# A change to a kernel

A Trainium2 kernel in raw Bass. Each change is traced through the code before it is run; then its result is given, and at the end why.

## The inputs

From the reference program:

~~~python
D_MODEL = 2048
BATCH = 1
SEQ = 256
DEPTH = 1
POOL_WIDTH = 1024
POOL_GROUPS = 4
POOL_WINDOWS = (2, 4, 8, 16)
POOL_GROUP_DIM = POOL_WIDTH // POOL_GROUPS
CONF_WIDTH = 1024
CONF_KERNEL = 31
SCONV_WIDTH = 1024
SCONV_KERNEL = 3
N_BRANCH = 3
OFF_POOL = POOL_WIDTH
OFF_CONF = OFF_POOL + 2 * CONF_WIDTH
OFF_SCONV = OFF_CONF + 3 * SCONV_WIDTH
D_IN = OFF_SCONV + N_BRANCH * D_MODEL
D_FF = 5504
FFN_KERNEL = 3
EPS = 1e-6
DEPTH_2 = 2
GRID_W = 64
CTX_LEN = 256
HD = 64
H_A = 8
D_A = H_A * HD
H_B = 12
HKV_B = 4
D_B = H_B * HD
KV_B = HKV_B * HD
H_C = 6
NOPE_C = 128
ROPE_DIM = 64
QK_C = NOPE_C + ROPE_DIM
V_C = 128
D_C = H_C * V_C
Q_LORA = 768
KV_LORA = 512
D_MIX = D_A + D_B + D_C
N_IN = 3 * D_A + D_B + 2 * KV_B + Q_LORA + KV_LORA + ROPE_DIM + D_MIX
NA_ROWS = 8
NA_COLS = 16
SW_WINDOW = 128
SW_BLOCK = 128
Q_BLOCK = 128
ROPE_BASE = 10000.0
ADA_SCALE = 0.5
NEG_INF = -1e30
_drawn_inputs = setup_inputs
def setup_inputs(seed=0):
    out = dict(first_inputs(seed))
    for name, value in second_inputs(seed + 1).items():
        if name != "x":
            out[name + "_2"] = value
    return out
def setup_inputs(seed=0):
    import zlib
    import numpy as np
    out = dict(_drawn_inputs(seed))
    spreads = {}
    factors = {'gate_b': 8.0,
     'pool_scale': 2.673,
     'conf_conv_b': 4.894,
     'conf_ln_g': 3.374,
     'conf_ln_b': 8.0,
     'ctx_2': 3.242,
     'norm_w_2': 8.0,
     'b_ada_2': 8.0,
     'qn_a_2': 8.0,
     'kn_a_2': 8.0,
     'rpb_a_2': 8.0,
     'qn_b_2': 8.0,
     'kn_b_2': 8.0,
     'sink_b_2': 8.0,
     'qa_norm_2': 8.0,
     'kva_norm_2': 8.0,
     'w_qb_2': 4.386,
     'qn_c_2': 8.0,
     'kn_c_2': 8.0}
    for name, (base, spread) in spreads.items():
        noise = np.random.default_rng([zlib.crc32(name.encode()), seed]).standard_normal(out[name].shape)
        drawn = base * np.exp(spread * noise) if base else spread * noise
        out[name] = __import__('jax').numpy.asarray(drawn.astype(out[name].dtype))
    for name, factor in factors.items():
        out[name] = (out[name] * factor).astype(out[name].dtype)
    return out
~~~

## The kernel

This version passes the check below. Parts that the changes do not touch are left out, as marked.

~~~python
from contextlib import ExitStack
import numpy as np
import concourse.bass as bass
from concourse import mybir
F32 = mybir.dt.float32
F32R = mybir.dt.float32r
ALU = mybir.AluOpType
ACT = mybir.ActivationFunctionType
AX_X = mybir.AxisListType.X
P = 128
D = 2048
S = 256
KD = D // P
EPS = 1e-6
SLOTS = 8
HI_SLOTS = 4
QW = 8 * P
BANKS = 4
# ... lines 19 to 25 left out
KB = BR // P
# ... lines 27 to 32 left out
FF_CH = D_FF // P
FF_GROUP = 8
FF_GROUPS = FF_CH // FF_GROUP
FF_REST = FF_CH - FF_GROUPS * FF_GROUP
# ... lines 37 to 49 left out
MOD_FFN = [0, 2, 2, 0, 2, 2, 2, 0, 2, 2, 0, 2, 2, 2, 0, 2] + [0] * LATE + [2, 0] * 5 + [0] * 3
assert len(MOD_FFN) == 2 * FF_GROUP + KD and sum(MOD_FFN) == 32
def weave(quarters, mods, before=0, lags=(0, 1, 2)):
    out, pos, cpos, a, n = [], 0, 0, 0, len(quarters)
# ... lines 54 to 73 left out
FFN_WEAVE = weave([2] * 2 * FF_GROUP + [1] * KD, MOD_FFN, lags=(0, 2, 3))
REST_WEAVE = weave([2] * 2 * FF_REST + [1] * KD, [0] * (2 * FF_REST + KD))
# ... lines 76 to 83 left out
FFN_BLOCKS = sum(MOD_FFN) // 8
# ... lines 85 to 97 left out
Q0, T0 = {}, {}
_q = _t = 0
for _name, _nq, _nt in PHASES:
    Q0[_name], T0[_name] = _q, _t
    _q, _t = _q + _nq, _t + _nt
NQ = _q
def _banks():
    banks, free, last = [], [], {}
    for name, _, nt in PHASES:
        for t in range(nt):
            ts = len(banks)
# ... lines 109 to 115 left out
BANK, FREE = _banks()
# ... lines 117 to 127 left out
        elif name in ("z0", "z1"):
# ... lines 129 to 134 left out
SQ = _converted()
# ... lines 136 to 165 left out
def repeat(eng, count, body, peel=0):
    n = count - peel
    if n > 1:
        with eng.Fori(0, n) as i:
            body(i)
    elif n == 1:
        body(0)
    for i in range(n, count):
        body(i)
# ... lines 175 to 178 left out
def build(nc, stream, xT, ctxT, params, consts, natten, out):
    resid = nc.dram_tensor("resid_dram", (P, KD * 2 * S), F32, kind="Internal").ap()
    KIB = 1024
# ... lines 182 to 202 left out
    hcat = sb("hcat", [KD, 4 * S], F32R, "hcat")
    thirdcat = sb("thirdcat", [KB, 2 * S], F32R, "q")
# ... lines 205 to 232 left out
    hfull = sb("hfull", [2, 2, S], F32, "q", 28 * KIB)
    ln_sum = sb("ln_sum", [2, S], F32, "q", 20 * KIB)
    up = sb("up", [S], F32, "work", 6 * KIB)
# ... lines 236 to 238 left out
    tmp = sb("tmp", [2, 2 * S], F32, "work", 12 * KIB)
# ... lines 240 to 256 left out
    with ExitStack() as ctx:
        psum = ctx.enter_context(nc.psum_tensor("psum", [P, 8, 512], F32))
        def sem(name):
            return ctx.enter_context(nc.semaphore(name))
        raw_in = [sem(f"raw_in{i}") for i in range(SLOTS)]
        hi_ready = sem("hi_ready")
        lo_ready = sem("lo_ready")
        weights_used = sem("weights_used")
        psum_free = sem("psum_free")
# ... lines 266 to 326 left out
        ycat_hi = sem("ycat_hi")
        ycat_lo = sem("ycat_lo")
        spilled = sem("spilled")
        half_done = sem("half_done")
        resid_in = [sem(f"resid_in{i}") for i in range(2)]
        out_done = sem("out_done")
        x_tile = sem("x_tile")
# ... lines 334 to 339 stand in the diff
        h_lo = sem("h_lo")
        ones = cv("ones")
        halves = cv("halves")
        jobs = []
        src_no = cat_no = pair_no = 0
        def job(name, srcs, n, width, scale=(), cat=(), after=None, roped=False, eps=EPS, at_=None, pairs=None):
            nonlocal src_no, cat_no, pair_no
# ... lines 347 to 354 left out
        JOBS_OF = {}
# ... lines 356 to 359 left out
        def rst_of(j, p0=0, p1=P):
            w = jobs[j]["width"]
            if jobs[j]["at"]:
                return jobs[j]["at"][1][p0:p1]
            return cq_rst[p0:p1, 0:w] if jobs[j]["name"] == "cq" else rst[p0:p1, j % 2, 0:w]
# ... lines 365 to 373 left out
        group("norm2", lambda: running("norm2", racc[:, 0, 0:S], 0, rst[:, 0, 0:S]))
        group("hc0", lambda: running("hc0", racc[:, 0, S:2 * S], S, rst[:, 0, S:2 * S], (0, 1)))
# ... lines 376 to 511 left out
        def pair_of(l, kind, c, qt):
            q0 = P * qt
# ... lines 514 to 524 left out
            elif kind == "b":
                t = c // 3
                u.update(qk=[[(qkv[r, c, q0:q0 + P], qkv[r, 6 + t, k0:k0 + nk]) for r in halves_]], v=[P * t, P * t + HD],
                         nv=HD, y=X[:, 4 + c, q0:q0 + P], sink=H_B * l + B_ORDER[2 * c])
# ... lines 529 to 531 left out
            else:
                u.update(qk=[[(cqk[:, 2 * c + a, q0:q0 + P], cqk[:, KN + 2 * c + a, k0:k0 + nk]) for a in range(2)],
                             [(cqk[r, QROPE + c, q0:q0 + P], cqk[r, KR + c, k0:k0 + nk]) for r in halves_]],
                         v=[P * (2 * c), P * (2 * c + 1)], nv=P, y=X[:, 10 + 2 * c:12 + 2 * c, q0:q0 + P])
# ... lines 536 to 550 left out
            z0 = sum(Z_SPLIT[l][:"ab".index(kind) + 1])
            for s, p in at.items():
                assert p < 2 or pairs[PAIRS_OF[f"{kind}{l}"][p - 2]]["c"] + (0 if kind == "a" else 4) < z0 + (s - 2) // 4
            return at
        PIECE = {"pooled": 0, "sconv": 8, "acc": 16, "ffn": 32}
        XT = {"wo": 0, "ffn": KD, "out0": 2 * KD, "out1": 3 * KD + 1}
        RS = {"ln": 0, "wo": KB, "ctx": KB + KD, "ffn": KB + 2 * KD, "out0": KB + 3 * KD}
# ... lines 558 to 563 stand in the diff
        @block.sync
        def _(sp):
            def x_piece(i):
                n = KD // X_PIECES
                sp.dma_start(X[:, n * i:n * i + n, 0:S], xT[:, n * i:n * i + n, :]).then_inc(x_in[i], 16)
            def first(n):
                sp.wait_ge(weights_used, n + 1)
# ... lines 571 to 573 left out
            first(0)
            x_piece(1)
            first(1)
# ... lines 577 to 579 left out
            for n in range(2, 5):
                first(n)
            sp.dma_start(par[:, KD:], params[:, KD:]).then_inc(params_in, 16)
            first(5)
            sp.dma_start(con[:, 2 * P:], consts[:, 2 * P:CO["invcount"]]).then_inc(consts_in, 16)
            sp.dma_start(invcount[:, :], consts[:, CO["invcount"]:]).then_inc(consts_in, 16)
            first(6)
            first(7)
            def load(n0, i):
                for k in range(SLOTS):
                    n = n0 + SLOTS * i + k
                    sp.wait_ge(weights_used, n + 1)
# ... lines 592 to 594 left out
            n = SLOTS
            while n < NQ:
                turns = 0
                while n % SLOTS == 0 and n + SLOTS * (turns + 1) <= NQ and \
                        not any(n + SLOTS * turns + k in CHUNKS for k in range(SLOTS)):
# ... lines 600 to 603 left out
                else:
                    sp.wait_ge(weights_used, n + 1)
                    w = used(n, 0)
                    sp.dma_start(raw[:, n % SLOTS, 0:w], stream[n][:, 0:w]).then_inc(raw_in[n % SLOTS], 16)
# ... lines 608 to 614 left out
        def _(act):
            def hi(c, d=0):
# ... lines 617 to 620 left out
                act.wait_ge(raw_in[slot], 16 * (s // SLOTS + 1) + 16 // SLOTS * d)
                act.wait_ge(weights_used, (SQ[c - HI_SLOTS] + SLOTS if c >= HI_SLOTS else HI_SLOTS + c) + d + 1)
                n = used(s, d)
                act.activation(whi[:, c % HI_SLOTS, 0:n], raw[:, slot, 0:n], ACT.Copy).then_inc(hi_ready, 1)
# ... lines 625 to 659 left out
            def piece(n, nb, cat, k, c0):
                act.wait_ge(piece_ready, n + nb + 1)
                act.activation(pick(cat, k, c0, c0 + S), tmp[:, n % 2, 0:S], ACT.Copy).then_inc(piece_hi, 1)
            def of_tile(func, dst, bank, s, d, no, nb, bias=0.0, width=S, scale=1.0):
                act.wait_ge(weights_used, s + d + SLOTS + 1)
# ... lines 665 to 671 left out
            def pair(j, m):
# ... lines 673 to 681 left out
                act.activation(hcat[:, 2 * m:2 * m + 2, S * c:S * c + S], hfull[:, n % 2, :, :],
                               ACT.Copy).then_inc(h_hi, 1)
# ... lines 684 to 701 left out
            def conf(i):
                for k in range(8):
                    if not (isinstance(i, int) and k + AHEAD < FRONT):
                        hi(C0["conf"] + k + AHEAD, 8 * i)
                    if k % 2 == 1:
                        act.wait_ge(h1_tmp, 4 * i + (k // 2 + 1))
                        act.activation(pick(hcat, 4 * i + k // 2, 0, S), tmp[:, k // 2 % 2, 0:S],
                                       ACT.Copy).then_inc(h1_hi, 1)
# ... lines 710 to 717 left out
            for k in range(16):
                hi(C0["pool"] + k + AHEAD)
                if k % 2 == 1:
                    t = k // 2
                    act.wait_ge(weights_used, Q0["pool"] + k + SLOTS + 1)
                    if t >= 2:
                        act.wait_ge(piece_ready, PIECE["pooled"] + t - 1)
                    act.activation(pool_input(t)[:, PADW:], psum[:, (T0["pool"] + t) % BANKS, 0:S],
                                   ACT.Copy).then_inc(pool_copied, 1)
                    act.drain().then_inc(psum_free, 1)
# ... lines 728 to 742 left out
            for k in range(2):
                hi(C0["mix"] + k + AHEAD)
                act.wait_ge(weights_used, Q0["mix"] + k + SLOTS + 1)
# ... lines 746 to 769 left out
            def ln_at(t):
# ... lines 771 to 776 left out
                elif t == 8:
                    root(JOBS_OF["ln"][0])
                elif t in (10, 11):
# ... lines 780 to 782 left out
                elif t in (12, 13):
                    for k in four:
                        act.wait_ge(ln_ready, KB + k + 1)
                        act.activation(thirdcat[:, k, 0:S], conv[:, k, :], ACT.Copy).then_inc(ln_act, 1)
# ... lines 787 to 789 left out
            def y_hi(l, g):
# ... lines 791 to 795 left out
                act.activation(hcat[:, at:at + b - a, 0:chunks_w(l)], X[:, a:b, 0:chunks_w(l)], ACT.Copy).then_inc(ycat_hi, 1)
# ... lines 797 to 801 left out
            def wo(i):
                for k in range(8):
                    hi(C0["wo"] + k + AHEAD, 8 * i)
                    if k % 2 == 1:
                        t, d = k // 2, 4 * i
                        act.wait_ge(x_tile, XT["wo"] + t + d + 1)
                        act.wait_ge(rsq_used, RS["wo"] + t + d + 1)
                        act.activation(pick(hcat, 4 * i + t, 0, S), pick(X, 4 * i + t, 0, S), ACT.Identity,
# ... lines 810 to 817 stand in the diff
                        no = SIG["ffn"] + c + cb
                        act.wait_ge(gate_ready, c + cb + d + 1)
                        act.wait_ge(sig_used, no + d + 1)
                        act.activation(sig[:, no % 2, :], half[:, c % 2, :], ACT.Sigmoid).then_inc(sig_ready, 1)
                    elif 0 < t <= 2 * n:
                        piece(PIECE["ffn"] + c + cb, d, thirdcat, c, 0)
                    if e["nq"] == 2:
                        hi(c0 + e["cpos"] + 1 + AHEAD, FFN_Q * g)
                    if at_:
                        at_(t)
            def rest_extra(t):
                if t == 0:
                    root(JOBS_OF["norm2"][0])
                if t >= 2 * FF_REST:
                    k = t - 2 * FF_REST
# ... lines 833 to 835 left out
            def ctx_extra(t):
                m = t - 2 * FF_GROUP
                if t == 1:
                    root(JOBS_OF["hc0"][0])
                if m >= 0 and m % 2 == 1:
                    pair(JOBS_OF["hc0"][0], m // 2)
            def finished(k):
                act.wait_ge(x_tile, XT["ffn"] + k + 1)
                act.wait_ge(rsq_used, RS["ffn"] + k + 1)
                square(RS["ffn"] + k, k % 2, 0, [lambda: X[:, k, 0:S]] * 2, [fin_gain[:, k:k + 1], 1.0])
            def last_extra(t):
                if t == 0:
                    act.wait_ge(vector_stage, STAGE["silu_c"])
                    act.activation(fin_gain[:, :], fin_gain[:, :], ACT.Sqrt)
# ... lines 850 to 859 stand in the diff
                first = T0[f"{name}{l}"]
                for u, (s, nq) in enumerate(t[0:2] for t in tiles_):
                    hi(SQ.index(s) + AHEAD)
                    if name == "a" and l and Z_PAIRS + u < KD // 2:
                        pair(JOBS_OF["hc1"][0], Z_PAIRS + u)
                    for_heads(items[u], first, l)
                    if nq == 2:
                        hi(SQ.index(s) + 1 + AHEAD)
                return items[len(tiles_):]
            def for_heads(todo, first, l):
                for it in sorted(todo, key=lambda it: it[0] not in ("sq", "csq")):
                    if it[0] == "fin":
                        root(it[1])
                    elif it[0] == "csq":
# ... lines 874 to 877 left out
                        if C["psum"]:
                            act.wait_ge(weights_used, tiles_of_c[l][C["tile"]][0] + SLOTS + 1)
                        else:
                            act.wait_ge(psum_free, copied(first, C["tile"]))
# ... lines 882 to 884 left out
                    elif it[0] in ("kfin", "qfin"):
                        col_root(l, it[1] + (3 if it[0] == "qfin" else 0))
                    elif it[0] == "vt":
                        n = it[1]
                        act.wait_ge(vt_ready, n + 1)
                        act.activation(vtok[:, :, vts[n][1]:vts[n][1] + P],
                                       psum[:, 7, :].rearrange("p (t c) -> p t c", t=4),
                                       ACT.Copy).then_inc(vt_used, 1)
                    elif it[0] == "cat" and it[2] < len(jobs[it[1]]["cat"]):
                        cat_hi_part(jobs[it[1]], it[2])
                    elif it[0] == "sq":
                        act.wait_ge(psum_free, copied(first, it[4]))
# ... lines 897 to 914 left out
            def transposed(no):
# ... lines 916 to 919 left out
                act.activation(probsT[:, :, 0:nk], psum[:, T_BANK:T_BANK + 2, 0:nk], ACT.Copy).then_inc(pt_ready, 1)
# ... lines 921 to 993 left out
        def _(vec):
# ... lines 995 to 998 left out
            def lo(c, d=0, dc=None):
# ... lines 1000 to 1003 left out
                vec.wait_ge(hi_ready, c + (d if dc is None else dc) + 1)
                n = used(s, d)
                vec.tensor_tensor(wlo[:, slot, 0:n], raw[:, slot, 0:n], whi[:, c % HI_SLOTS, 0:n].bitcast(F32),
                                  ALU.subtract).then_inc(lo_ready, 1)
            def tile_done(s, d):
                vec.wait_ge(weights_used, s + d + SLOTS + 1)
# ... lines 1010 to 1022 left out
            def deviation(j):
# ... lines 1024 to 1026 left out
                vec.tensor_scalar(r, sum_of(j), 1.0 / J["n"], J["eps"], ALU.mult,
                                  ALU.add).then_inc(stat_ready, 1)
# ... lines 1029 to 1054 left out
            def pair(j, m, between=None):
# ... lines 1056 to 1064 left out
                if m:
                    vec.wait_ge(h_hi, n + 2)
                    vec.tensor_tensor(hcat[:, 2 * m - 2:2 * m, 2 * S + S * c:3 * S + S * c], hfull[:, (n - 1) % 2, :, :],
                                      hcat[:, 2 * m - 2:2 * m, S * c:S * c + S].bitcast(F32),
                                      ALU.subtract).then_inc(h_lo, 1)
# ... lines 1070 to 1078 left out
            vec.sem_inc(psum_free, BANKS)
# ... lines 1080 to 1083 left out
            for i in range(X_PIECES):
                n = KD // X_PIECES
                for k in range(n * i, n * i + n):
                    vec.wait_ge(xg_hi, k + 1)
                    vec.scalar_tensor_tensor(hcat[:, k, 3 * S:4 * S], X[:, k, 0:S], pv("norm1_g", k),
                                             hcat[:, k, S:2 * S].bitcast(F32), ALU.mult, ALU.subtract).then_inc(xg_lo, 1)
# ... lines 1090 to 1097 left out
            def conf(i):
                for k in range(8):
                    s, d = Q0["conf"] + k, 8 * i
                    ps = psum[:, (T0["conf"] + k // 2) % BANKS, 0:S]
                    if k % 2 == 1:
                        kk = 4 * i + k // 2
                        vec.wait_ge(h1_hi, 4 * i + (k // 2 + 1))
                        vec.tensor_tensor(pick(hcat, kk, 2 * S, 3 * S), tmp[:, k // 2 % 2, 0:S],
                                          pick(hcat, kk, 0, S).bitcast(F32), ALU.subtract).then_inc(h1_lo, 1)
# ... lines 1107 to 1111 left out
                    elif k % 4 == 1:
                        tile_done(s, d)
                        vec.tensor_tensor(half[:, 1, :], ps, rst_of(norm1), ALU.mult).then_inc(psum_free, 1)
                    else:
                        tile_done(s, d)
                        vec.tensor_tensor(half[:, 0, :], ps, rst_of(norm1), ALU.mult).then_inc(psum_free, 1)
# ... lines 1118 to 1137 left out
            def piece_low(n, cat, k, c0, loff):
                vec.wait_ge(piece_hi, n + 1)
                vec.tensor_tensor(cat[:, k, c0 + loff:c0 + loff + S], tmp[:, n % 2, 0:S], cat[:, k, c0:c0 + S].bitcast(F32),
                                  ALU.subtract).then_inc(piece_lo, 1)
# ... lines 1142 to 1167 left out
            def sconv(i):
                for k in range(24):
# ... lines 1170 to 1177 left out
                    if k % 6 == 3:
# ... lines 1179 to 1181 left out
                        vec.tensor_tensor(half[:, 0, :], psum[:, bank, 0:S], sig[:, no % 2, :],
                                          ALU.mult).then_inc(psum_free, 2)
# ... lines 1184 to 1190 left out
                    if k % 6 == 5:
# ... lines 1192 to 1194 left out
                        vec.tensor_tensor(tmp[:, n % 2, 0:S], psum[:, bank, 0:S], half[:, 1, :],
                                          ALU.mult).then_inc(psum_free, 1)
# ... lines 1197 to 1199 left out
            vec.wait_ge(piece_lo, PIECE["sconv"] + KB - 1 + 2)
            piece_low(PIECE["sconv"] + KB - 1, hcat, KB - 1, S, 2 * S)
            for k in range(2):
                lo(C0["mix"] + k + AHEAD)
                for m in range(4):
                    t = 4 * k + m
                    vec.wait_ge(mixed_hi, t + 1)
                    vec.scalar_tensor_tensor(hcat[:, KB + t, 3 * S:4 * S], psum[:, BANK[T0["mix"] + t], 0:S],
                                             pv("pool_scale", t), hcat[:, KB + t, S:2 * S].bitcast(F32), ALU.mult,
                                             ALU.subtract).then_inc(psum_free, 1)
            vec.drain().then_inc(mixed_lo, 1)
            def branch(name):
                def body(i):
                    for k in range(24):
                        s, d = Q0[name] + k, 24 * i
                        lo(C0[name] + k + AHEAD, d)
                        if k % 3 == 2:
# ... lines 1217 to 1222 left out
                            vec.tensor_tensor(dst, psum[:, (T0[name] + 2 * t + 1) % BANKS, 0:S], sig[:, no % 2, :],
                                              ALU.mult).then_inc(psum_free, 2)
# ... lines 1225 to 1229 left out
                            else:
                                n = PIECE["acc"] + t
                                vec.wait_ge(piece_lo, n + 8 * i + 1)
                                vec.tensor_tensor(tmp[:, n % 2, 0:S], acc, dst, ALU.add).then_inc(piece_ready, 1)
# ... lines 1234 to 1275 left out
            def y_lo(l, g):
# ... lines 1277 to 1279 left out
                vec.tensor_tensor(hcat[:, at:at + b - a, 2 * S:2 * S + w], X[:, a:b, 0:w],
                                  hcat[:, at:at + b - a, 0:w].bitcast(F32), ALU.subtract).then_inc(ycat_lo, 1)
            def mean_squares(l, g):
# ... lines 1283 to 1298 left out
                vec.tensor_tensor(st, own, other, ALU.add).then_inc(col_used, 1)
                fence()
                vec.tensor_scalar(st, st, 1.0 / QK_C, EPS, ALU.mult, ALU.add).then_inc(mean_sq_ready, 1)
# ... lines 1302 to 1319 left out
            def add_up(bank, j):
                xj = pick(X, j, 0, S)
                vec.tensor_tensor(xj, psum[:, bank, 0:S], xj, ALU.add).then_inc(psum_free, 1)
# ... lines 1323 to 1332 left out
            vec.tensor_scalar(fin_gain[:, :], fin_gain[:, :], EPS, None, ALU.add)
            stage("silu_c")
            def wo(i):
                for k in range(8):
                    s, d = Q0["wo"] + k, 8 * i
                    if k % 2 == 0:
                        lo(C0["wo"] + k + AHEAD, d)
# ... lines 1340 to 1342 left out
                    add_to_x((T0["wo"] + k // 2) % BANKS, j)
                    lo(C0["wo"] + k + AHEAD, d)
                    vec.wait_ge(norm2_hi, 4 * i + (k // 2 + 1))
                    vec.scalar_tensor_tensor(pick(hcat, j, 2 * S, 3 * S), pick(X, j, 0, S), pv("norm2_g", j),
                                             pick(hcat, j, 0, S).bitcast(F32), ALU.mult,
                                             ALU.subtract).then_inc(norm2_lo, 1)
            repeat(vec, 4, wo)
# ... lines 1350 to 1354 left out
            def mod_add(e, block0):
                for b in e["add"]:
                    vec.wait_ge(fold_ready, block0 + b + 1)
                    parts = psum[:, 6, :].rearrange("p (j g r) -> p r j g", j=4, r=32)
                    for c in range(2):
                        vec.tensor_reduce(row_sum[:, c, :], parts[:, c, :, :], AX_X, ALU.add)
                    fence()
                    for c in range(2):
# ... lines 1363 to 1369 stand in the diff
                        lo(c0 + e["cpos"] + k + AHEAD, d, FFN_C * g)
                    if at_:
                        at_(t)
                    s = q0 + e["pos"] + e["nq"] - 1
                    tile_done(s, d)
                    if t < 2 * n:
# ... lines 1376 to 1383 stand in the diff
                        axpy(dst[:, 1:S], up[:, 0:S - 1], pv("ffn_w", w0 + 1))
                        fence()
                        axpy(dst[:, 2:S], up[:, 0:S - 2], pv("ffn_w", w0))
                        if v == 0:
                            vec.drain().then_inc(gate_ready, 1)
                        else:
                            no, m = SIG["ffn"] + cb + c, PIECE["ffn"] + cb + c
                            fence()
                            vec.wait_ge(sig_ready, no + cd + 1)
                            gate = half[:, c % 2, :]
                            vec.tensor_tensor(gate, gate, sig[:, no % 2, :], ALU.mult)
                            vec.drain().then_inc(sig_used, 1)
                            vec.wait_ge(piece_lo, m + cd + 1)
                            vec.tensor_tensor(tmp[:, m % 2, 0:S], gate, dst, ALU.mult).then_inc(piece_ready, 1)
                    elif at_ is last_extra:
                        add_to_x((t0 + t) % BANKS, t - 2 * n)
                    else:
                        add_up((t0 + t) % BANKS, t - 2 * n)
                    mod_add(e, FFN_BLOCKS * g + block0)
                    mod_rows(e, s, d)
# ... lines 1404 to 1409 stand in the diff
                    gains(0)
                if t == 1:
                    deviation(JOBS_OF["hc0"][0])
                if m >= 0 and m % 2 == 1:
                    pair(JOBS_OF["hc0"][0], m // 2)
            def last_extra(t):
                if t == 0:
                    pair(JOBS_OF["hc0"][0], KD // 2)
# ... lines 1418 to 1424 stand in the diff
                for u, (s, nq) in enumerate(t[0:2] for t in tiles_):
                    if name == "a" and l and Z_PAIRS + u <= KD // 2:
                        pair(JOBS_OF["hc1"][0], Z_PAIRS + u)
                    if u < len(tiles_) - 1 or name != "c":
                        lo(SQ.index(s) + AHEAD)
                    for_heads(items[u], l)
                    if nq == 2:
                        lo(SQ.index(s) + 1 + AHEAD)
                    w, dst, j = tiles_[u][5:8]
                    tile_done(s + nq - 1, 0)
                    ps = psum[:, BANK[T0[f"{name}{l}"] + u], 0:w]
                    if name == "c" and u >= 23 and (u - 23) % 3 == 0:
                        vec.wait_ge(csq_ready, CSQS * l + 7 + u - 23 + 1)
                        vec.tensor_scalar(dst[:, j, 0:w], ps, pv("qn_cr", l), None, ALU.mult).then_inc(psum_free, 1)
                        vec.drain().then_inc(rope_in, 1)
                    else:
                        vec.tensor_copy(dst[:, j, 0:w], ps).then_inc(psum_free, 1)
# ... lines 1442 to 1444 left out
            def for_heads(todo, l):
                for it in todo:
# ... lines 1447 to 1450 left out
                    elif it[0] == "kpe":
# ... lines 1452 to 1454 left out
                    elif it[0] == "rope":
                        r = it[1]
                        t = tmp[:, r % 2, 0:S]
# ... lines 1458 to 1521 left out
            def z_done(l, z):
# ... lines 1523 to 1525 left out
                vec.scalar_tensor_tensor(X[:, z, 0:w], tmp[:, no % 2, 0:w], 1.0, psum[:, BANK[T0[name] + t], 0:w], ALU.add,
                                         ALU.mult).then_inc(psum_free, 1)
# ... lines 1528 to 1556 left out
            for l in range(LAYERS):
# ... lines 1558 to 1606 left out
                def out_tile(l, j, bank, s, d):
# ... lines 1608 to 1622 left out
                    last.then_inc(psum_free, 1)
                def out_tiles(i):
                    for k in range(8):
                        lo(C0["out1"] + k + AHEAD, 8 * i)
                        if k % 2 == 1:
                            out_tile(1, 4 * i + k // 2, BANK[T0["out1"] + k // 2], Q0["out1"] + k, 8 * i)
# ... lines 1629 to 1634 left out
                else:
                    gains(1)
                    for t, e in enumerate(OUT_WEAVE):
                        for k in range(2 if t < KD - 1 else 1):
                            lo(C0["out0"] + 2 * t + k + AHEAD)
                        s = Q0["out0"] + e["pos"] + 1
                        out_tile(0, t, BANK[T0["out0"] + t], s, 0)
# ... lines 1642 to 1645 left out
        def _(pe):
            def weight(c, col, n=P):
                return whi[:, c % HI_SLOTS, col:col + n], wlo[:, SQ[c] % SLOTS, col:col + n]
            def tile(s, d, ts, td, cat, c0, loff, width, nq=2, nch=8, k0=0, ready=None, beside_=None):
                pe.wait_ge(psum_free, FREE[ts] + td)
                dst = psum[:, BANK[ts], 0:width]
                for q in range(nq):
                    pe.wait_ge(lo_ready, s + q + d + 1)
                    if ready:
                        ready(q)
                    for k in range(nch):
                        kk = (k0 + 8 * q + k) % KD
                        h, l_ = weight(s + q, P * k)
                        pe.matmul(dst, h, cat[:, kk, c0:c0 + width], start=(q == 0 and k == 0), stop=False)
                        pe.matmul(dst, h, cat[:, kk, c0 + loff:c0 + loff + width], start=False, stop=False)
                        last = pe.matmul(dst, l_, cat[:, kk, c0:c0 + width], start=False,
                                         stop=(q == nq - 1 and k == nch - 1))
                        if k == nch - 1:
# ... lines 1664 to 1669 stand in the diff
                        tile(C0[name] + 2 * t, 2 * step * i, T0[name] + t, step * i, cat, c0, loff, width, k0=k0)
                if not skip:
                    repeat(pe, count // step, body)
                else:
                    body(0, skip)
                    with pe.Fori(1, count // step) as i:
                        body(i)
            def mod_quarters(mods, q0, d):
                for m, (pos, a) in enumerate(mods):
                    s, q = q0 + pos, a % 8
                    if m % 2 == 0:
                        for s_ in (q0 + pos_ for pos_, _ in mods[m:m + 2]):
                            pe.wait_ge(raw_in[s_ % SLOTS], 16 * (s_ // SLOTS + 1) + 16 // SLOTS * d)
                    for k in range(2):
                        j = 2 * q + k
                        g = j % 4
                        last = pe.matmul(psum[32 * g:32 * g + 32, 4 + a // 8 % 2, :], cs[:, j, :],
                                         raw[:, s % SLOTS, 512 * k:512 * k + 512], start=(j < 4), stop=(j >= 12))
                    last.then_inc(weights_used, 1)
            def mod_fold(e, block0):
                for b in e["fold"]:
                    pe.wait_ge(rows_ready, block0 + b + 1)
# ... lines 1692 to 1694 left out
            def first_two(name, ready):
                s, t, width = C0[name], T0[name], S
                pe.wait_ge(psum_free, FREE[t + 1])
                def one(tile_, kk):
                    h, l_ = weight(s + 2 * tile_ + kk // 8, P * (kk % 8))
                    dst = psum[:, (t + tile_) % BANKS, 0:width]
                    pe.matmul(dst, h, hcat[:, kk, 0:width], start=(kk == 0), stop=False)
                    pe.matmul(dst, h, hcat[:, kk, 2 * S:2 * S + width], start=False, stop=False)
                    return pe.matmul(dst, l_, hcat[:, kk, 0:width], start=False, stop=(kk == KD - 1))
                pe.wait_ge(lo_ready, s + 1)
                for k in range(0, KD, 2):
# ... lines 1706 to 1708 left out
                    if kk == 7:
                        last.then_inc(weights_used, 1)
                    if k == 0:
                        pe.wait_ge(lo_ready, s + 3)
# ... lines 1713 to 1715 left out
                last.then_inc(weights_used, 2)
                pe.wait_ge(lo_ready, s + 4)
                for kk in range(8, KD):
                    last = one(1, kk)
                last.then_inc(weights_used, 1)
# ... lines 1721 to 1723 left out
            def ctx_part(tile_, q):
                s = C0["z0"] + 2 * tile_ + q
                pe.wait_ge(lo_ready, s + 1)
                dst = psum[:, (T0["z0"] + tile_) % BANKS, S:2 * S]
                for k in range(8):
                    kk = 8 * q + k
                    h, l_ = weight(s, P * k)
# ... lines 1731 to 1753 left out
            pe.sem_inc(weights_used, SLOTS)
            HC = (hcat, 0, 2 * S, S)
            pe.wait_ge(psum_free, 1)
            for kk in range(KD):
                if kk % 8 == 0:
                    pe.wait_ge(lo_ready, kk // 8 + 1)
                pe.wait_ge(xg_lo, kk + 1)
                h, l_ = weight(kk // 8, P * (kk % 8))
# ... lines 1762 to 1764 left out
                if kk % 8 == 7:
                    last.then_inc(weights_used, 1)
# ... lines 1767 to 1774 left out
            pe.wait_ge(piece_lo, PIECE["sconv"] + 2)
            for k in range(2):
                s = C0["mix"] + k
                pe.wait_ge(lo_ready, s + 1)
                for m in range(4):
                    t = 4 * k + m
                    pe.wait_ge(psum_free, FREE[T0["mix"] + t])
                    dst = psum[:, BANK[T0["mix"] + t], 0:S]
                    for c in range(2):
                        h, l_ = weight(s, P * (2 * m + c))
# ... lines 1785 to 1788 left out
                last.then_inc(weights_used, 1)
            def branch(name, cat, c0, loff, k0):
                def body(i):
                    for t in range(8):
                        s, ts = C0[name] + 24 * i + 3 * t, T0[name] + 16 * i + 2 * t
                        tile(s, 0, ts, 0, *HC)
                        tile(s + 2, 0, ts + 1, 0, cat, c0, loff, S, nq=1, k0=k0)
# ... lines 1796 to 1799 left out
            def ln_at(t):
# ... lines 1801 to 1803 left out
                elif t == 7:
                    run_job(JOBS_OF["ln"][0])
            pe.wait_ge(piece_lo, PIECE["acc"] + 2)
# ... lines 1807 to 1810 left out
            branch("br_b", thirdcat, 0, S, 0)
            tile(C0["wo"], 0, T0["wo"], 0, hcat, S, 2 * S, S,
                 ready=lambda q: pe.wait_ge(piece_lo, PIECE["acc"] + 8 * q + 8 + 2))
            tiles("wo", 16, 4, hcat, S, 2 * S, S, skip=1)
            def late(q0, d, t0, td, nch, ready):
                for first in (True, False):
                    if not first:
                        ready()
                    for t in range(LATE):
                        if first:
                            pe.wait_ge(psum_free, t0 + t + td + 1)
                        for kk in range(nch - 1) if first else (nch - 1,):
                            h, l_ = weight(q0 + t, P * kk)
                            if first and kk == 0:
                                pe.wait_ge(lo_ready, q0 + t + d + 1)
                            dst = psum[:, (t0 + t) % BANKS, 0:S]
                            pe.matmul(dst, h, thirdcat[:, kk, 0:S], start=(kk == 0), stop=False)
                            pe.matmul(dst, h, thirdcat[:, kk, S:2 * S], start=False, stop=False)
# ... lines 1829 to 1841 stand in the diff
                        late(s, dc, t0 + t, td, n, lambda: ready(n))
                    elif t >= 2 * n + LATE:
                        tile(s, dc, t0 + t, td, thirdcat, 0, S, S, nq=1, nch=n)
                    mod_fold(e, FFN_BLOCKS * g + block0)
                    mod_quarters(e["mods"], q0, FFN_Q * g)
                    if at_ is not None and t == 0:
                        run_job(at_)
            pe.wait_ge(vector_stage, STAGE["silu_c"])
# ... lines 1850 to 1858 stand in the diff
                for u, (s, nq, nch, cat, k0, w) in enumerate(t[0:6] for t in tiles_):
                    if u == 1 and PAIRS_OF[f"{name}{l}"][0]:
                        pe.wait_ge(o_used, PAIRS_OF[f"{name}{l}"][0])
                    for_heads(items[u], first, l)
                    ready = None
                    if name == "a" and l and u == 4:
                        ready = lambda q: pe.wait_ge(h_lo, jobs[JOBS_OF["hc1"][0]]["pair0"] + 4 * q + 4 + 2)
# ... lines 1866 to 1869 left out
                    tile(SQ.index(s), 0, first + u, 0, cat, 0, 2 * S, w, nq=nq, nch=nch, k0=k0, ready=ready)
                return items[len(tiles_):]
            def for_heads(todo, first, l):
                for it in todo:
                    if it[0] == "sum":
                        sums(it[1], it[2], it[3])
                    elif it[0] == "col":
# ... lines 1877 to 1888 left out
                    elif it[0] == "spread":
# ... lines 1890 to 1909 left out
                    elif it[0] == "vt":
                        n, t = it[1], it[2]
                        pe.wait_ge(psum_free, copied(first, t))
# ... lines 1913 to 1971 left out
            def last_out0(c, quarters=(0, 1)):
                s, bank = C0["out0"] + OUT_WEAVE[-1]["cpos"], 5 if c else BANK[T0["out0"] + KD - 1]
                if not c:
                    pe.wait_ge(psum_free, FREE[T0["out0"] + KD - 1])
                for q in quarters:
                    pe.wait_ge(lo_ready, s + q + 1)
                    for k in range(8):
                        kk = 8 * q + k
                        h, l_ = weight(s + q, P * k)
# ... lines 1981 to 1984 left out
                    if c:
                        last.then_inc(weights_used, 1)
                return last
            def out_chunks(l, t, a, b):
                s, ts, w = C0[f"out{l}"] + 2 * t, T0[f"out{l}"] + t, chunks_w(l)
                dst = psum[:, BANK[ts], 0:w]
                if a == 0:
                    pe.wait_ge(psum_free, FREE[ts])
                for kk in range(a, b):
                    if kk in (a, 8):
                        pe.wait_ge(lo_ready, s + kk // 8 + 1)
                    if kk in [first for first, _ in YCAT]:
                        pe.wait_ge(ycat_lo, len(YCAT) * l + sum(first <= kk for first, _ in YCAT))
                    h, l_ = weight(s + kk // 8, P * (kk % 8))
# ... lines 1999 to 2002 left out
                    if kk % 8 == 7:
                        last.then_inc(weights_used, 1)
            for l in range(LAYERS):
                w = chunks_w(l)
                e = Z_WEAVE[l][0]
                if l == 0:
                    pe.wait_ge(h_lo, jobs[JOBS_OF["hc0"][0]]["pair0"] + KD // 2 + 2)
                    pe.wait_ge(psum_free, T0["z0"] + 2)
# ... lines 2011 to 2025 left out
                        tile(C0[f"z{l}"] + e["cpos"], 0, T0[f"z{l}"] + t, 0, hcat, 0, 2 * S, w)
# ... lines 2027 to 2033 left out
                pe.wait_ge(psum_free, BANKS + 1 + max(t for t in q_tiles if BANK[t] in (S_BANK, S_BANK + 1)))
# ... lines 2035 to 2066 left out
        def _(pool):
            def piece(n, nb, cat, k, c0, loff):
                pool.wait_ge(piece_hi, n + nb + 1)
                pool.tensor_tensor(pick(cat, k, c0 + loff, c0 + loff + S), tmp[:, n % 2, 0:S],
                                   pick(cat, k, c0, c0 + S).bitcast(F32), ALU.subtract).then_inc(piece_lo, 1)
# ... lines 2072 to 2100 left out
            for c in range(KB - 1):
                piece(PIECE["sconv"] + c, 0, hcat, c, S, 2 * S)
# ... lines 2103 to 2105 left out
            pool.tensor_tensor(ln_sum[:, 0, :], conv[:, 0, :], conv[:, 1, :], ALU.add)
            for k in range(2, KB):
                pool.drain()
                pool.tensor_tensor(ln_sum[:, 0, :], ln_sum[:, 0, :], conv[:, k, :], ALU.add)
            pool.drain().then_inc(conv_pool, 1)
            def add_square(no, ring, d, acc):
                pool.wait_ge(rsq_ready, no + d + 1)
                pool.tensor_tensor(acc, acc, rsq[:, ring, 0:acc.shape[-1]], ALU.add)
# ... lines 2114 to 2119 left out
            for t in range(KD):
                piece(PIECE["acc"] + t, 0, hcat, t, S, 2 * S)
            pool.wait_ge(vector_stage, STAGE["acc_cat"])
            pool.dma_start(X[:, :, S:2 * S], ctxT).then_inc(ctx_in, 16)
            def wo(i):
                for t in range(4):
                    add_square(RS["wo"] + t, t % 2, 4 * i, racc[:, 0, 0:S])
            pool.memset(racc[:, :, :], 0.0)
            pool.drain()
            repeat(pool, 4, wo)
            pool.drain().then_inc(sq_ready, 1)
            for c in range(FF_REST):
                piece(PIECE["ffn"] + c, 0, thirdcat, c, 0, S)
            for k in range(KD):
                add_square(RS["ctx"] + k, k % 2, 0, racc[:, 0, S:2 * S])
            pool.drain().then_inc(sq_ready, 1)
# ... lines 2136 to 2142 stand in the diff
            def biases_in(name):
                for n in PAIRS_OF[name]:
                    b = pairs[n]["bias"]
                    if b is not None:
                        if b >= BIASES:
                            prev = next(u for u in pairs if u["bias"] == b - BIASES)
                            pool.wait_ge(max_ready, prev["no"] + 1)
# ... lines 2150 to 2176 left out
def _stream(w):
# ... lines 2178 to 2188 left out
    up = _quarters(w["ffn_up"][0])
# ... lines 2190 to 2197 left out
    for g in range(-1, FF_GROUPS):
        b = FF_REST + FF_GROUP * (g + 1)
        a = 0 if g < 0 else FF_REST + FF_GROUP * g
        weave_ = FFN_WEAVE if g >= 0 else REST_WEAVE
# ... lines 2202 to 2307 left out
~~~

## The check

Each version is built for the chip and then run in the instruction-level simulator with its race detector on. The run must end, and the outputs must be finite and agree with the reference within bounds. A version can fail by a data race, a semaphore race, a deadlock, NaN or inf, wrong values, a read of memory that it has not written, or a refusal by the build. The simulator fills memory that was never written with NaN and refuses most reads of bytes that still belong to an earlier tile. The race detector takes semaphore waits and drains, with what follows from them, as order. Queue order serves between TensorE's matmuls and transposes, except in the row-tile case below; on another engine it does not order a compute instruction's write after an earlier compute instruction's read, whatever the distance. It also counts as data races, when nothing orders them, two engines on one PSUM bank and 32-partition quadrant, reads included; two matmuls from different row tiles of one tiling mode into one bank and quadrant; and two Pool instructions in which different Q7 cores both read or both write the same 16 partitions, the cores being counted from each operand's start partition. A wait on an engine's compute instruction covers its earlier compute instructions. Most reads of SBUF or PSUM bytes last written under another tensor's name are refused, padding included.

## Change 1, to the kernel above

~~~diff
--- before.py
+++ after.py
@@ -334,6 +334,11 @@
         rsq_ready = sem("rsq_ready")
         rsq_used = sem("rsq_used")
         norm2_hi = sem("norm2_hi")
+        norm2_rst = sem("norm2_rst")
+        h2_tmp = sem("h2_tmp")
+        h2_hi = sem("h2_hi")
+        h2_lo = sem("h2_lo")
+        up_right = sem("up_right")
         norm2_lo = sem("norm2_lo")
         scaled_ready = sem("scaled_ready")
         h_hi = sem("h_hi")
@@ -558,6 +563,8 @@
         SIG = {"conf": 0, "sconv": 8, "br_c": 16, "br_a": 32, "br_b": 48, "ffn": 64, "z0": 64 + FF_CH, "z1": 64 + FF_CH + KD}
         Z_TILE = [[(name, t) for name, n in zip((f"z{l}", f"za{l}", f"zb{l}"), Z_SPLIT[l]) for t in range(n)]
                   for l in range(LAYERS)]
+        def h2_stage(k):
+            return hfull[:, k // 2 % 2, k % 2, :]
         def pool_input(t):
             return upad[:, 0, :] if t % 2 else upad_even
         block = ctx.enter_context(nc.Block())
@@ -810,8 +817,13 @@
                                        scale=pv("norm2_g", 4 * i + t)).then_inc(norm2_hi, 1)
                         square(RS["wo"] + t, t % 2, d, [lambda: pick(X, 4 * i + t, 0, S)], [1.0])
             repeat(act, 4, wo)
-            def ffn(weave_, c0, cb, n, g=0, at_=None):
+            def ffn(weave_, c0, cb, n, g=0, at_=None, wide=None):
                 for t, e in enumerate(weave_):
+                    if wide is not None and 0 < t <= 2 * n:
+                        ts = T0["ffn"] + 32 * wide + t - 1
+                        act.wait_ge(weights_used, SQ[c0 + weave_[t - 1]["cpos"] + 1] + SLOTS + 1)
+                        act.wait_ge(psum_free, BANKS + ts - 1)
+                        act.activation(tmp[:, (t - 1) % 2, S:2 * S], psum[:, BANK[ts], S:2 * S], ACT.Copy).then_inc(up_right, 1)
                     hi(c0 + e["cpos"] + AHEAD, FFN_Q * g)
                     c, d = (t - 1) // 2, FF_GROUP * g
                     if 0 < t <= 2 * n and t % 2 == 1:
@@ -850,10 +862,15 @@
                     act.drain()
                 if t > 2 * FF_GROUP:
                     finished(t - 2 * FF_GROUP - 1)
+            def norm_extra(t):
+                k = t - 2
+                if 0 <= k < KD:
+                    act.wait_ge(h2_tmp, k + 1)
+                    act.activation(hcat[:, k, S:2 * S], h2_stage(k), ACT.Copy).then_inc(h2_hi, 1)
             ffn(REST_WEAVE, C0["ffn_rest"], 0, FF_REST, at_=rest_extra)
             for g in range(FF_GROUPS):
                 ffn(FFN_WEAVE, C0["ffn"] + FFN_C * g, FF_REST + FF_GROUP * g, FF_GROUP,
-                    at_={FF_GROUPS - 2: ctx_extra, FF_GROUPS - 1: last_extra}.get(g))
+                    at_={0: norm_extra, FF_GROUPS - 2: ctx_extra, FF_GROUPS - 1: last_extra}.get(g), wide=g if 0 < g < FF_GROUPS - 1 else None)
             finished(KD - 1)
             def projected(name, l):
                 tiles_, items = projections(name, l)
@@ -1363,7 +1380,7 @@
                         j = 4 * block0 + 4 * b
                         dst = ada_t[:, c, j:j + 4] if isinstance(j, int) else ada_t[:, c, bass.ds(j, 4)]
                         vec.tensor_tensor(dst, row_sum[:, c, :], pv("b_ada", j, 4), ALU.add)
-            def ffn(weave_, c0, q0, t0, cb, block0, n, g=0, at_=None):
+            def ffn(weave_, c0, q0, t0, cb, block0, n, g=0, at_=None, wide=None):
                 d = FFN_Q * g
                 for t, e in enumerate(weave_):
                     for k in range(e["nq"]):
@@ -1376,8 +1393,13 @@
                         c, v, cd = t // 2, t % 2, FF_GROUP * g
                         dst = half[:, 2 * v + c % 2, :]
                         w0 = ((cd + (cb + c)) * 2 + v) * FF_K
-                        vec.tensor_tensor(up[:, :], psum[:, (t0 + t) % BANKS, 0:S], rst_of(JOBS_OF["norm2"][0]),
-                                          ALU.mult).then_inc(psum_free, 1)
+                        if wide is None:
+                            vec.tensor_tensor(up[:, :], psum[:, (t0 + t) % BANKS, 0:S], rst_of(JOBS_OF["norm2"][0]),
+                                              ALU.mult).then_inc(psum_free, 1)
+                        else:
+                            vec.wait_ge(up_right, 2 * FF_GROUP * (wide - 1) + t + 1)
+                            vec.tensor_tensor(up[:, :], psum[:, (t0 + t) % BANKS, 0:S], tmp[:, t % 2, S:2 * S],
+                                              ALU.add).then_inc(psum_free, 1)
                         fence()
                         vec.tensor_scalar(dst, up[:, :], pv("ffn_w", w0 + 2), None, ALU.mult)
                         fence()
@@ -1404,6 +1426,7 @@
             def rest_extra(t):
                 if t == 0:
                     deviation(JOBS_OF["norm2"][0])
+                    vec.drain().then_inc(norm2_rst, 1)
             def ctx_extra(t):
                 m = t - 2 * FF_GROUP
                 if t == 0:
@@ -1418,7 +1441,8 @@
             ffn(REST_WEAVE, C0["ffn_rest"], Q0["ffn_rest"], T0["ffn_rest"], 0, 0, FF_REST, at_=rest_extra)
             for g in range(FF_GROUPS):
                 ffn(FFN_WEAVE, C0["ffn"] + FFN_C * g, Q0["ffn"] + FFN_Q * g, T0["ffn"] + 32 * g,
-                    FF_REST + FF_GROUP * g, FFN_BLOCKS * g, FF_GROUP, at_={FF_GROUPS - 2: ctx_extra, FF_GROUPS - 1: last_extra}.get(g))
+                    FF_REST + FF_GROUP * g, FFN_BLOCKS * g, FF_GROUP, at_={FF_GROUPS - 2: ctx_extra, FF_GROUPS - 1: last_extra}.get(g),
+                    wide=g if 0 < g < FF_GROUPS - 1 else None)
             stage("x_ffn")
             def projected(name, l):
                 tiles_, items = projections(name, l)
@@ -1664,6 +1688,18 @@
                             last.then_inc(weights_used, 1)
                         if beside_ and k % 4 == 3:
                             beside_(2 * q + k // 4)
+            def wide_tile(s, ts, c0):
+                pe.wait_ge(psum_free, FREE[ts])
+                for q in range(2):
+                    pe.wait_ge(lo_ready, s + q + 1)
+                    for k in range(8):
+                        h, l_ = weight(s + q, P * k)
+                        both = hcat[:, 8 * q + k, :].rearrange("p (l t c) -> p t l c", l=2, t=2)[:, c0 // S, :, :]
+                        pe.matmul(psum[:, BANK[ts], :].rearrange("p (l c) -> p l c", l=2), h, both,
+                                  start=(q == 0 and k == 0), stop=False)
+                        last = pe.matmul(psum[:, BANK[ts], 0:S], l_, both[:, 0, :], start=False,
+                                         stop=(q == 1 and k == 7))
+                    last.then_inc(weights_used, 1)
             def tiles(name, count, step, cat, c0, loff, width, skip=0, k0=0):
                 def body(i, t0=0):
                     for t in range(t0, step):
@@ -1829,13 +1865,15 @@
                             last = pe.matmul(dst, l_, thirdcat[:, kk, 0:S], start=False, stop=not first)
                         if not first:
                             last.then_inc(weights_used, 1)
-            def ffn(weave_, c0, q0, t0, cb, block0, n, g=0, at_=None, first=None):
+            def ffn(weave_, c0, q0, t0, cb, block0, n, g=0, at_=None, first=None, wide=False):
                 def ready(k):
                     pe.wait_ge(piece_lo, FF_GROUP * g + (PIECE["ffn"] + cb + k + 2))
                 dc, td = FFN_C * g, 32 * g
                 for t, e in enumerate(weave_):
                     s = c0 + e["cpos"]
-                    if t < 2 * n:
+                    if t < 2 * n and wide:
+                        wide_tile(s, t0 + t, S)
+                    elif t < 2 * n:
                         tile(s, dc, t0 + t, td, *HC, ready=first if t == 0 else None)
                     elif t == 2 * n:
                         ready(n - 1)
@@ -1850,9 +1888,11 @@
             ffn(REST_WEAVE, C0["ffn_rest"], Q0["ffn_rest"], T0["ffn_rest"], 0, 0, FF_REST, at_=JOBS_OF["norm2"][0],
                 first=lambda q: pe.wait_ge(norm2_lo, 8 * q + 8))
             for g_ in range(FF_GROUPS):
+                if g_ == 1:
+                    pe.wait_ge(h2_lo, KD)
                 ffn(FFN_WEAVE, C0["ffn"] + FFN_C * g_, Q0["ffn"] + FFN_Q * g_, T0["ffn"] + 32 * g_,
                     FF_REST + FF_GROUP * g_, FFN_BLOCKS * g_, FF_GROUP,
-                    at_=JOBS_OF["hc0"][0] if g_ == FF_GROUPS - 2 else None)
+                    at_=JOBS_OF["hc0"][0] if g_ == FF_GROUPS - 2 else None, wide=0 < g_ < FF_GROUPS - 1)
             def projected(name, l):
                 tiles_, items = projections(name, l)
                 first = T0[f"{name}{l}"]
@@ -2136,7 +2176,26 @@
             def ffn_group(g):
                 for c in range(FF_GROUP):
                     piece(PIECE["ffn"] + FF_REST + c, FF_GROUP * g, thirdcat, c, 0, S)
-            repeat(pool, FF_GROUPS, ffn_group)
+            def h2_product(k):
+                pool.tensor_tensor(h2_stage(k), hcat[:, k, 0:S].bitcast(F32), hcat[:, k, 2 * S:3 * S].bitcast(F32), ALU.add)
+                pool.drain()
+                pool.tensor_tensor(h2_stage(k), h2_stage(k), rst_of(JOBS_OF["norm2"][0]), ALU.mult)
+                pool.drain().then_inc(h2_tmp, 1)
+            def h2_low(k):
+                pool.wait_ge(h2_hi, k + 1)
+                pool.tensor_tensor(hcat[:, k, 3 * S:4 * S], h2_stage(k), hcat[:, k, S:2 * S].bitcast(F32),
+                                   ALU.subtract).then_inc(h2_lo, 1)
+            pool.wait_ge(norm2_rst, 1)
+            pool.wait_ge(weights_used, Q0["wo"] + 31 + SLOTS + 1)
+            for t in range(KD + 2):
+                if t >= 2 and t % 2 == 0:
+                    piece(PIECE["ffn"] + FF_REST + t // 2 - 1, 0, thirdcat, t // 2 - 1, 0, S)
+                if t >= 2:
+                    h2_low(t - 2)
+                if t < KD:
+                    h2_product(t)
+            with pool.Fori(1, FF_GROUPS) as g_:
+                ffn_group(g_)
             for k in range(KD):
                 add_square(RS["ffn"] + k, k % 2, 0, racc[:, 1, :])
             pool.drain().then_inc(sq_ready, 2)
~~~

### Trace

1. The diff, hunk by hunk.
 - Five semaphores: norm2_rst, h2_tmp, h2_hi, h2_lo, up_right.
 - `h2_stage(k)`: a ring of four [P, S] pieces inside hfull.
 - ScalarE ffn: for wide groups, copies PSUM columns S:2S to `tmp[:, (t-1)%2, S:2S]`.
 - ScalarE `norm_extra` in group 0: writes hcat S:2S.
 - VectorE ffn: adds the PSUM left half to tmp instead of multiplying by rst.
 - VectorE `rest_extra`: a drain that increments norm2_rst.
 - TensorE `wide_tile` for groups 1 to 3, with a wait on h2_lo before group 1.
 - Pool: h2 products and low parts, interleaved with group 0's pieces; then `Fori(1, FF_GROUPS)`.

2. Constants: FF_CH = 5504/128 = 43, so FF_GROUPS = 5 and FF_REST = 3. Wide groups are 1, 2, 3. Groups 0 and 4 and the rest keep `*HC`, which reads hcat at 0:S and 2S:3S.

3. Arithmetic of the wide tile. `hcat[:, kk, :]` has 1024 elements, viewed as (l, t, c) = (2, 2, 256). Index t = 1 gives columns 256:512 for l = 0 and 768:1024 for l = 1. These are the places written by ScalarE (`hcat[:, k, S:2 * S]`, high) and Pool (`3 * S:4 * S`, low). The first matmul fills 512 fp32 columns, exactly one 2 KiB bank: h·high on the left, h·low on the right. The second adds l_·high to the left. Left plus right is the former three-term sum. Only the first matmul has start, and it covers the whole bank. The right half never sees stop=True. Does that matter? On hardware it does not: the Trainium skill's PSUM page says last_mm has no observable effect there, and the weights_used wait orders the read.

4. Is normalization applied once? `h2_product` adds hcat 0:S and 2S:3S, giving x·norm2_g, and multiplies by rst. The wide VectorE branch drops rst. Group 4 reads unchanged columns 0:S and still multiplies. Each path is normalized once.

5. Are the Pool inputs ready? `pool.wait_ge(norm2_rst, 1)` follows a VectorE drain after `deviation(norm2)`, which is after all of VectorE's norm2_lo writes, themselves behind norm2_hi. The body of deviation is partly left out, but the same VectorE ffn iteration uses rst right after it. The wait `Q0["wo"] + 31 + SLOTS + 1` covers all 32 wo quarters, the last printed readers of hcat S:2S and 3S:4S. ScalarE writes only after h2_tmp, so it inherits that order.

6. Pool ring by hand. t=0: product 0 into stage 0. t=1: product 1. t=2: piece 0, low 0, product 2. t=3: low 1, product 3. t=4: piece 1, low 2, product 4, which overwrites stage 0. Low 0 read stage 0 at t=2 and was followed by drains in products 2 and 3. ScalarE's read of stage 0 was covered by low 0's `h2_hi` wait. The in-place second product has a drain between. At t=17 low 15 runs; pieces run at t=2,4..16, indices 0 to 7, eight in all. The Fori then covers groups 1 to 4, so piece_lo counts agree.

7. Can group 0 lock? ScalarE at t=2 does its piece 0, then `norm_extra(2)` waits h2_tmp ≥ 1, met by product 0. Pool at t=2 needs piece_hi of piece 0, issued before norm_extra, then h2_hi ≥ 1. At t=9 ScalarE needs h2_tmp ≥ 8, product 7, from Pool t=7; that needs low 5, h2_hi 6 from ScalarE t=7. At t=17 ScalarE needs product 15, from Pool t=15, after piece 6 (ScalarE t=14). VectorE's piece_lo wait for piece c asks only for earlier pieces: Pool t=2c, fed by ScalarE t=2c and earlier, while VectorE is at 2c+1. Every dependence points backward.

8. Does the ScalarE right-half copy lock the weight pipeline? At iteration t it waits for tile t-1, whose quarters end at cpos(t)-1. Conversions through cpos(t)-1+AHEAD were issued earlier, so the tile can finish. For t=1 of a group, the t=0 iteration has done its two. VectorE at tile t waits up_right after its low conversions, fed by ScalarE iteration t; ScalarE iteration t+1 then issues the copy. At odd t the gate_ready wait comes after the copy VectorE needs. No cycle appears.

9. Counts of up_right: each wide group increments 16 times, t = 1..16. VectorE group 1, t=0 waits 1; group 2, t=7 waits 16+8 = 24; group 3, t=15 waits 48, the final total. Single producer in queue order.

10. tmp slot reuse. ScalarE for tile ts waits psum_free ≥ BANKS+ts-1. VectorE begins with BANKS, so tile ts-2's release makes BANKS+ts-1. That release sits on the tensor_tensor that reads the tmp slot, so the write follows the read. `late` uses the same scale: ts+1 frees a four-bank ring.

11. Bank conflict? ScalarE reads right of bank BANK[ts] after weights_used passes the second quarter. VectorE reads the same bank only after up_right, so they do not overlap. TensorE rewrites it only after VectorE's release. VectorE takes one PSUM input and one SBUF input. Pool touches SBUF only.

12. Group 3 overlap with hc0. `ctx_extra` pairs start at m=1, t=17, and write ctx columns S:2S and 3S:4S; group 4 still needs 0:S. Do they overwrite wide operands? ScalarE passed the weights_used wait for tile 15 at t=16, and VectorE passed tile_done(15). The wide reads are finished.

13. hfull bytes: 28 to 32 KiB of "q"; thirdcat takes 8·512·4 = 16 KiB from 0, and ln_sum 20 to 22 KiB. Its old use in group 3 follows h2_lo through TensorE and weights_used, and h2_lo follows all ScalarE and Pool reads. Other tensors on these bytes are declared in lines left out. Each stage is completely written as hfull before being read. tmp's right half is likewise written by ScalarE under that name before VectorE reads it; whether mod_rows uses it is left out.

14. TensorE waits h2_lo ≥ 16 before group 1. Each low follows its h2_hi, so both columns are ready. Group 0's Pool pieces precede the last lows and do not depend on group 1.

15. Forecast: no fault follows from the printed lines. The riskiest new access is ScalarE's read of the right half beside VectorE's read of the same bank, closed by `vec.wait_ge(up_right, ...)`; next is hc0 overwriting hcat, closed by the weights_used waits. The remaining doubt is the undisplayed layout around hfull.

Verdict before the run: it passes the check (chance of passing: 85 in 100).

### Result

The version passed the check. It also gave the right result on a Trainium2 chip.

## Why change 1 passed

A near version failed with a data race:

~~~text
RaceCondition: Single-core race (core 0)
WRITE(hcat_53) without proper synchronization with prior op READ(hcat_53) which is PE instruction #11213, but this WRITE is only synchronized with PE instructions through #11160.
Prior Instruction I-23785 :  PE Matmult out=[dt.float32@psum_set+1024:[[4096, 128], [1, 512]]] in=[dt.float32r@hcat_53_set+12544:[[16384, 128], [512, 2], [1, 256]], dt.float32r@whi_51_set+3584:[[4096, 128], [1, 128]]] start_tensor_calc=False stop_tensor_calc=False tile_size=(128, 128) tile_position=(0, 0) 
[cut]
~~~

From that version to this one:

~~~diff
--- before.py
+++ after.py
@@ -871,5 +871,5 @@
             for g in range(FF_GROUPS):
                 ffn(FFN_WEAVE, C0["ffn"] + FFN_C * g, FF_REST + FF_GROUP * g, FF_GROUP,
-                    at_={0: norm_extra, FF_GROUPS - 2: ctx_extra, FF_GROUPS - 1: last_extra}.get(g), wide=g if g else None)
+                    at_={0: norm_extra, FF_GROUPS - 2: ctx_extra, FF_GROUPS - 1: last_extra}.get(g), wide=g if 0 < g < FF_GROUPS - 1 else None)
             finished(KD - 1)
             def projected(name, l):
@@ -1443,5 +1443,5 @@
                 ffn(FFN_WEAVE, C0["ffn"] + FFN_C * g, Q0["ffn"] + FFN_Q * g, T0["ffn"] + 32 * g,
                     FF_REST + FF_GROUP * g, FFN_BLOCKS * g, FF_GROUP, at_={FF_GROUPS - 2: ctx_extra, FF_GROUPS - 1: last_extra}.get(g),
-                    wide=g if g else None)
+                    wide=g if 0 < g < FF_GROUPS - 1 else None)
             stage("x_ffn")
             def projected(name, l):
@@ -1893,5 +1893,5 @@
                 ffn(FFN_WEAVE, C0["ffn"] + FFN_C * g_, Q0["ffn"] + FFN_Q * g_, T0["ffn"] + 32 * g_,
                     FF_REST + FF_GROUP * g_, FFN_BLOCKS * g_, FF_GROUP,
-                    at_=JOBS_OF["hc0"][0] if g_ == FF_GROUPS - 2 else None, wide=g_ > 0)
+                    at_=JOBS_OF["hc0"][0] if g_ == FF_GROUPS - 2 else None, wide=0 < g_ < FF_GROUPS - 1)
             def projected(name, l):
                 tiles_, items = projections(name, l)
~~~

The easiest place to break is the sharing of hcat columns `S:2 * S` and `3 * S:4 * S` between the new normalized operand and hc0. `ctx_extra` calls `pair(...)` from t = 17 of group 3, and `last_extra` finishes it on VectorE in group 4. The condition `0 < g < FF_GROUPS - 1` makes group 3 the last wide group. Group 4 returns to `*HC`, which reads only `0:S` and `2 * S:3 * S`. For group 3 itself, ScalarE passes the `weights_used` wait for tile 15 at t = 16, and VectorE passes `tile_done`, before the first pair writes.

The near version used `wide=g if g else None` and `wide=g_ > 0`, so group 4 also read the shared columns. Its message names such a read: offset 12544 = 12·1024 + 256 is chunk 12 from column S, with [512, 2] taking the low half at 3S too. The write is ordered only through PE #11160, while the read is #11213. The writer is cut off; likely it is an hc0 pair write, because TensorE can enter group 4 before those writes are done. Had those writes been ordered before group 4's reads instead, group 4 would have read context data.

The deciding rule, from the check and the message, is that a write needs a wait covering every earlier read by another engine.

The trace in hindsight. Step 12 decided it: it names the hc0 overwrite, states that "group 4 still needs 0:S", and finds the waits that cover group 3. It rested partly on the left-out body of `pair` for the columns.

Step 7 is false in one value: "asks only for earlier pieces: Pool t=2c". Waits such as `PIECE["acc"] + 2` imply that piece_lo starts at 2, so VectorE's `m + cd + 1` needs pieces through c-2, which Pool does at t = 2c-2. No cycle follows either way.

Step 15 ranks the shared bank above the hcat columns; the near version broke on the columns. The pass settles, for the checker, the doubts about hfull's neighbours and tmp's right half in step 13, and about `deviation` in step 5.

To carry over. When a precomputed operand is parked in columns that another job later fills, find the first iteration that writes them and check that the last reader, with TensorE running ahead, is covered by a wait before it.
